# RWKV triangular solve: each doubling step's V products issued as one run with a new parity-swapped layout, with fewer evacuations and handshakes

A Trainium2 kernel in raw Bass, reviewed for correctness before it was run.

## The reference

~~~python
import math
import jax, jax.numpy as jnp
from jax import lax
import numpy as np
D_MODEL = 1024
BATCH = 1
SEQ = 256
DEPTH = 2
MEM_LEN = 256
XA_HEADS = 4
XA_HEAD_DIM = D_MODEL // XA_HEADS
D_FF = 256 * ((8 * D_MODEL // 3 + 255) // 256)
BRANCH_W = D_MODEL // 2
S5_GROUP = 16
S5_GROUPS = BRANCH_W // S5_GROUP
S5_STATE = 64
LRU_HEADS = 8
LRU_HEAD_DIM = BRANCH_W // LRU_HEADS
LRU_CONV = 4
LRU_C = 8.0
RW_HEAD_DIM = 64
RW_HEADS = BRANCH_W // RW_HEAD_DIM
RW_DECAY_RANK = 64
RW_A_RANK = 64
RW_GATE_RANK = 128
RW_COLS = 3 * BRANCH_W + RW_DECAY_RANK + RW_A_RANK + RW_GATE_RANK
N_BRANCH = 3
IN_COLS = BRANCH_W + 2 * BRANCH_W + RW_COLS + N_BRANCH * D_MODEL
IN_SPLITS = [BRANCH_W, 2 * BRANCH_W, 3 * BRANCH_W, 3 * BRANCH_W + RW_COLS]
RW_SPLITS = [BRANCH_W, 2 * BRANCH_W, 3 * BRANCH_W, 3 * BRANCH_W + RW_DECAY_RANK,
             3 * BRANCH_W + RW_DECAY_RANK + RW_A_RANK]
ALPHA = (2 * DEPTH) ** 0.25
BETA = (8 * DEPTH) ** -0.25
LN_EPS = 1e-5
RW_GN_EPS = 64e-5
kernel_name = "hybrid_s5_rglru_rwkv7_deepnorm_trunk"
F32 = jnp.float32
def layer_norm(x, g, b):
    xf = x.astype(F32)
    mu = jnp.mean(xf, -1, keepdims=True)
    var = jnp.mean(jnp.square(xf - mu), -1, keepdims=True)
    return ((xf - mu) * lax.rsqrt(var + LN_EPS) * g + b).astype(x.dtype)
def swiglu(x, wg, wu, wd):
    return (jax.nn.silu(x @ wg) * (x @ wu)) @ wd
def _lin_op(e1, e2):
    a1, b1 = e1
    a2, b2 = e2
    return a1 * a2, a2 * b1 + b2
def token_shift(z):
    return jnp.pad(z, ((0, 0), (1, 0), (0, 0)))[:, :-1]
def s5_branch(u, lam_re, lam_im, log_dt, b_re, b_im, c_re, c_im, d, glu_w1, glu_w2):
    bsz, seq, _ = u.shape
    uf = u.astype(F32).reshape(bsz, seq, S5_GROUPS, S5_GROUP)
    lam = lax.complex(lam_re.astype(F32), lam_im.astype(F32))
    dt = jnp.exp(log_dt.astype(F32))[:, None]
    lam_bar = jnp.exp(lam * dt)
    b_mat = lax.complex(b_re.astype(F32), b_im.astype(F32))
    c_mat = lax.complex(c_re.astype(F32), c_im.astype(F32))
    b_bar = ((lam_bar - 1.0) / lam)[..., None] * b_mat
    bu = jnp.einsum('bsgc,gpc->bsgp', uf.astype(jnp.complex64), b_bar)
    a_el = jnp.broadcast_to(lam_bar, (1, seq, S5_GROUPS, S5_STATE))
    _, states = lax.associative_scan(_lin_op, (a_el, bu), axis=1)
    y = jnp.real(jnp.einsum('bsgp,gcp->bsgc', states, c_mat))
    y = y + d.astype(F32).reshape(S5_GROUPS, S5_GROUP) * uf
    y = jax.nn.gelu(y.reshape(bsz, seq, BRANCH_W)).astype(u.dtype)
    return (y @ glu_w1) * jax.nn.sigmoid(y @ glu_w2)
def causal_depthwise_conv(x, w, b):
    ch = x.shape[-1]
    out = lax.conv_general_dilated(
        x, w[:, None, :].astype(x.dtype), window_strides=(1,), padding=[(LRU_CONV - 1, 0)],
        dimension_numbers=('NWC', 'WIO', 'NWC'), feature_group_count=ch)
    return out + b
def rglru_branch(zx, zy, conv_w, conv_b, wa, ba, wx, bx, lam, w_out):
    bsz, seq, _ = zx.shape
    xc = causal_depthwise_conv(zx, conv_w, conv_b)
    xh = xc.reshape(bsz, seq, LRU_HEADS, LRU_HEAD_DIM)
    gate_r = jax.nn.sigmoid((jnp.einsum('bshi,hij->bshj', xh, wa).reshape(bsz, seq, BRANCH_W) + ba).astype(F32))
    gate_i = jax.nn.sigmoid((jnp.einsum('bshi,hij->bshj', xh, wx).reshape(bsz, seq, BRANCH_W) + bx).astype(F32))
    log_a = -LRU_C * gate_r * jax.nn.softplus(-lam.astype(F32))
    a = jnp.exp(log_a)
    mult = jnp.sqrt(-jnp.expm1(2.0 * log_a))
    b_in = mult * gate_i * xc.astype(F32)
    _, h = lax.associative_scan(_lin_op, (a, b_in), axis=1)
    y = (h * jax.nn.gelu(zy.astype(F32))).astype(zx.dtype)
    return y @ w_out
def rwkv7_scan(r, w, k, v, a, b):
    bsz, _, h, n = r.shape
    def step(state, inp):
        r_t, w_t, k_t, v_t, a_t, b_t = inp
        sa = jnp.einsum('bhvk,bhk->bhv', state, a_t)
        state = (state * w_t[:, :, None, :] + sa[..., None] * b_t[:, :, None, :]
                 + v_t[..., None] * k_t[:, :, None, :])
        return state, jnp.einsum('bhvk,bhk->bhv', state, r_t)
    xs = tuple(jnp.moveaxis(t, 1, 0) for t in (r, w, k, v, a, b))
    _, ys = lax.scan(step, jnp.zeros((bsz, h, n, n), F32), xs)
    return jnp.moveaxis(ys, 0, 1)
def rwkv7_branch(z, mu, w0, w_up, a0, a_up, g_up, k_k, k_a, r_k, ln_g, ln_b, w_out):
    bsz, seq, _ = z.shape
    z = z + mu * (token_shift(z) - z)
    r, k, v, wd, ad, gd = jnp.split(z, RW_SPLITS, axis=-1)
    w_log = -jax.nn.softplus(-(w0 + jnp.tanh(wd) @ w_up).astype(F32)) - 0.5
    decay = jnp.exp(-jnp.exp(w_log))
    a = jax.nn.sigmoid((a0 + ad @ a_up).astype(F32))
    g = jax.nn.sigmoid(gd) @ g_up
    def heads(t):
        return t.astype(F32).reshape(bsz, seq, RW_HEADS, RW_HEAD_DIM)
    kk = heads(k * k_k)
    kk = kk * lax.rsqrt(jnp.sum(kk * kk, -1, keepdims=True) + 1e-12)
    k = k.astype(F32) * (1.0 + (a - 1.0) * k_a)
    rh, kh, vh, ah, wh = heads(r), heads(k), heads(v), heads(a), heads(decay)
    y = rwkv7_scan(rh, wh, kh, vh, -kk, kk * ah)
    y_mu = jnp.mean(y, -1, keepdims=True)
    y_var = jnp.mean(jnp.square(y - y_mu), -1, keepdims=True)
    y = ((y - y_mu) * lax.rsqrt(y_var + RW_GN_EPS)).reshape(bsz, seq, BRANCH_W) * ln_g + ln_b
    bonus = jnp.sum(rh * kh * r_k, -1, keepdims=True) * vh
    y = (y + bonus.reshape(bsz, seq, BRANCH_W)) * g
    return y.astype(z.dtype) @ w_out
def cross_attention(x, mem, wq, wkv, wo):
    bsz, seq, _ = x.shape
    q = (x @ wq).reshape(bsz, seq, XA_HEADS, XA_HEAD_DIM)
    k, v = jnp.split(mem @ wkv, 2, axis=-1)
    k = k.reshape(bsz, -1, XA_HEADS, XA_HEAD_DIM)
    v = v.reshape(bsz, -1, XA_HEADS, XA_HEAD_DIM)
    s = jnp.einsum('bshd,bmhd->bhsm', q, k).astype(F32) * (XA_HEAD_DIM ** -0.5)
    p = jax.nn.softmax(s, axis=-1).astype(x.dtype)
    o = jnp.einsum('bhsm,bmhd->bshd', p, v).reshape(bsz, seq, D_MODEL)
    return o @ wo
def setup_inputs(seed: int = 0) -> dict:
    key = jax.random.key(seed)
    ks = iter(jax.random.split(key, 64))
    L, D, F, W = DEPTH, D_MODEL, D_FF, BRANCH_W
    G, P, C = S5_GROUPS, S5_STATE, S5_GROUP
    def nrm(shape, scale):
        return jax.random.normal(next(ks), shape, F32) * scale
    def unif(shape, lo, hi):
        return jax.random.uniform(next(ks), shape, F32, lo, hi)
    def gain(shape):
        return 1.0 + nrm(shape, 0.02)
    lru_s = unif((L, W), 0.9, 0.999) ** (1.0 / LRU_C)
    inp = {}
    inp['x'] = nrm((BATCH, SEQ, D), 1.0)
    inp['mem'] = nrm((BATCH, MEM_LEN, D), 1.0)
    inp['ffn1_wg'] = nrm((L, D, F), D ** -0.5)
    inp['ffn1_wu'] = nrm((L, D, F), D ** -0.5)
    inp['ffn1_wd'] = nrm((L, F, D), BETA * F ** -0.5)
    inp['ln1_g'] = gain((L, D))
    inp['ln1_b'] = nrm((L, D), 0.01)
    inp['w_in'] = nrm((L, D, IN_COLS), D ** -0.5)
    inp['s5_lam_re'] = -0.5 + nrm((L, G, P), 0.01)
    inp['s5_lam_im'] = math.pi * jnp.arange(P, dtype=F32) + nrm((L, G, P), 0.01)
    inp['s5_log_dt'] = unif((L, G), math.log(1e-3), math.log(1e-1))
    inp['s5_b_re'] = nrm((L, G, P, C), (2 * C) ** -0.5)
    inp['s5_b_im'] = nrm((L, G, P, C), (2 * C) ** -0.5)
    inp['s5_c_re'] = nrm((L, G, C, P), (2 * P) ** -0.5)
    inp['s5_c_im'] = nrm((L, G, C, P), (2 * P) ** -0.5)
    inp['s5_d'] = nrm((L, W), 1.0)
    inp['s5_glu_w1'] = nrm((L, W, D), W ** -0.5)
    inp['s5_glu_w2'] = nrm((L, W, D), W ** -0.5)
    inp['lru_conv_w'] = nrm((L, LRU_CONV, W), LRU_CONV ** -0.5)
    inp['lru_conv_b'] = nrm((L, W), 0.01)
    inp['lru_wa'] = nrm((L, LRU_HEADS, LRU_HEAD_DIM, LRU_HEAD_DIM), LRU_HEAD_DIM ** -0.5)
    inp['lru_ba'] = nrm((L, W), 0.01)
    inp['lru_wx'] = nrm((L, LRU_HEADS, LRU_HEAD_DIM, LRU_HEAD_DIM), LRU_HEAD_DIM ** -0.5)
    inp['lru_bx'] = nrm((L, W), 0.01)
    inp['lru_lambda'] = jnp.log(lru_s) - jnp.log1p(-lru_s)
    inp['lru_w_out'] = nrm((L, W, D), W ** -0.5)
    inp['rw_mu'] = unif((L, RW_COLS), 0.0, 1.0)
    inp['rw_w0'] = jnp.linspace(-6.0, -1.0, W, dtype=F32) + nrm((L, W), 0.1)
    inp['rw_w_up'] = nrm((L, RW_DECAY_RANK, W), 0.1 * RW_DECAY_RANK ** -0.5)
    inp['rw_a0'] = nrm((L, W), 0.1)
    inp['rw_a_up'] = nrm((L, RW_A_RANK, W), 0.1 * RW_A_RANK ** -0.5)
    inp['rw_g_up'] = nrm((L, RW_GATE_RANK, W), RW_GATE_RANK ** -0.5)
    inp['rw_k_k'] = 0.85 + nrm((L, W), 0.02)
    inp['rw_k_a'] = gain((L, W))
    inp['rw_r_k'] = nrm((L, RW_HEADS, RW_HEAD_DIM), 0.1)
    inp['rw_ln_g'] = gain((L, W))
    inp['rw_ln_b'] = nrm((L, W), 0.01)
    inp['rw_w_out'] = nrm((L, W, D), W ** -0.5)
    inp['mix_w_out'] = nrm((L, D, D), BETA * D ** -0.5)
    inp['ln2_g'] = gain((L, D))
    inp['ln2_b'] = nrm((L, D), 0.01)
    inp['xa_wq'] = nrm((L, D, D), D ** -0.5)
    inp['xa_wkv'] = nrm((L, D, 2 * D), D ** -0.5)
    inp['xa_wo'] = nrm((L, D, D), BETA * D ** -0.5)
    inp['ln3_g'] = gain((L, D))
    inp['ln3_b'] = nrm((L, D), 0.01)
    inp['ffn2_wg'] = nrm((L, D, F), D ** -0.5)
    inp['ffn2_wu'] = nrm((L, D, F), D ** -0.5)
    inp['ffn2_wd'] = nrm((L, F, D), BETA * F ** -0.5)
    inp['ln4_g'] = gain((L, D))
    inp['ln4_b'] = nrm((L, D), 0.01)
    return inp
def reference(x, mem, ffn1_wg, ffn1_wu, ffn1_wd, ln1_g, ln1_b, w_in,
              s5_lam_re, s5_lam_im, s5_log_dt, s5_b_re, s5_b_im, s5_c_re, s5_c_im, s5_d,
              s5_glu_w1, s5_glu_w2,
              lru_conv_w, lru_conv_b, lru_wa, lru_ba, lru_wx, lru_bx, lru_lambda, lru_w_out,
              rw_mu, rw_w0, rw_w_up, rw_a0, rw_a_up, rw_g_up, rw_k_k, rw_k_a, rw_r_k,
              rw_ln_g, rw_ln_b, rw_w_out,
              mix_w_out, ln2_g, ln2_b,
              xa_wq, xa_wkv, xa_wo, ln3_g, ln3_b,
              ffn2_wg, ffn2_wu, ffn2_wd, ln4_g, ln4_b):
    bsz, seq, _ = x.shape
    for l in range(DEPTH):
        x = layer_norm(ALPHA * x + 0.5 * swiglu(x, ffn1_wg[l], ffn1_wu[l], ffn1_wd[l]), ln1_g[l], ln1_b[l])
        z = x @ w_in[l]
        z_s5, z_lx, z_ly, z_rw, z_gate = jnp.split(z, IN_SPLITS, axis=-1)
        y_s5 = s5_branch(z_s5, s5_lam_re[l], s5_lam_im[l], s5_log_dt[l], s5_b_re[l], s5_b_im[l],
                         s5_c_re[l], s5_c_im[l], s5_d[l], s5_glu_w1[l], s5_glu_w2[l])
        y_lru = rglru_branch(z_lx, z_ly, lru_conv_w[l], lru_conv_b[l], lru_wa[l], lru_ba[l],
                             lru_wx[l], lru_bx[l], lru_lambda[l], lru_w_out[l])
        y_rw = rwkv7_branch(z_rw, rw_mu[l], rw_w0[l], rw_w_up[l], rw_a0[l], rw_a_up[l], rw_g_up[l],
                            rw_k_k[l], rw_k_a[l], rw_r_k[l], rw_ln_g[l], rw_ln_b[l], rw_w_out[l])
        gates = jax.nn.sigmoid(z_gate.reshape(bsz, seq, N_BRANCH, D_MODEL))
        merged = gates[:, :, 0] * y_s5 + gates[:, :, 1] * y_lru + gates[:, :, 2] * y_rw
        x = layer_norm(ALPHA * x + merged @ mix_w_out[l], ln2_g[l], ln2_b[l])
        x = layer_norm(ALPHA * x + cross_attention(x, mem, xa_wq[l], xa_wkv[l], xa_wo[l]), ln3_g[l], ln3_b[l])
        x = layer_norm(ALPHA * x + 0.5 * swiglu(x, ffn2_wg[l], ffn2_wu[l], ffn2_wd[l]), ln4_g[l], ln4_b[l])
    return x
_drawn_inputs = setup_inputs
def setup_inputs(seed=0):
    import zlib
    import numpy as np
    out = dict(_drawn_inputs(seed))
    spreads = {}
    factors = {'ln1_b': 3.478,
     's5_lam_re': 64.0,
     's5_lam_im': 64.0,
     's5_log_dt': 64.0,
     's5_b_re': 64.0,
     's5_b_im': 64.0,
     's5_c_re': 64.0,
     's5_c_im': 64.0,
     'lru_conv_b': 8.0,
     'lru_ba': 200.0,
     'lru_bx': 64.0,
     'rw_w_up': 8.0,
     'rw_a0': 8.0,
     'rw_a_up': 8.0,
     'rw_k_k': 130.291,
     'rw_k_a': 8.0,
     'rw_ln_g': 8.0,
     'rw_ln_b': 35.707,
     'ln2_b': 3.469,
     'ln3_b': 3.683,
     'ln4_b': 3.533}
    for name, (base, spread) in spreads.items():
        noise = np.random.default_rng([zlib.crc32(name.encode()), seed]).standard_normal(out[name].shape)
        drawn = base * np.exp(spread * noise) if base else spread * noise
        out[name] = __import__('jax').numpy.asarray(drawn.astype(out[name].dtype))
    for name, factor in factors.items():
        out[name] = (out[name] * factor).astype(out[name].dtype)
    return out
~~~

## The kernel before

This version passed the check below.

Parts that the change does not touch are left out, as marked.

~~~python
from contextlib import ExitStack
import concourse.bass as bass
import numpy as np
from concourse import mybir
ALU = mybir.AluOpType
ACT = mybir.ActivationFunctionType
AX = mybir.AxisListType
F32 = mybir.dt.float32
F32R = mybir.dt.float32r
P = 128
D = 1024
T = 256
M = 256
L = 2
F = 2816
W = 512
NF = F // P
ND = D // P
NW = W // P
NT = T // P
H = T // 2
NS = 16
C = 64
NC = T // C
NQ = NW * NC
XH = 4
RW0 = 3 * W
RWT = 14
GATE0 = RW0 + RWT * P
ALPHA = (2 * L) ** 0.25
LN_EPS = 1e-5
GN_EPS = 64e-5
RAW = 6
SPLIT = 3
PIECE = 1024
HELD = 4
EDEC = float(np.exp(-0.5))
MAGIC = 1.5 * 2.0 ** 23
TWO_PI = 2.0 * np.pi
PI_A = 6.28125
PI_B = float(np.float32(TWO_PI - PI_A).view(np.uint32) & np.uint32(0xFFFFF000)) and float(
    np.array([np.float32(TWO_PI - PI_A).view(np.uint32) & np.uint32(0xFFFFF000)], np.uint32).view(np.float32)[0])
PI_C = float(TWO_PI - PI_A - PI_B)
ROWS_A = [("lam_re", NS), ("lam_im", NS), ("log_dt", NS), ("s5_d", NW), ("conv_w", 4 * NW), ("conv_b", NW),
          ("ba", NW), ("bx", NW), ("lam", NW), ("mu", RWT), ("w0", NW), ("a0", NW), ("k_k", NW), ("k_a", NW),
          ("r_k", NW), ("gn_g", NW), ("gn_b", NW)]
ROWS_B = [(f"ln{n}_{x}", ND) for n in range(4) for x in "gb"]
CONST = [("ident", P), ("heads", P), ("maskG", P), ("strictT", C), ("off1T", C)] + \
# ... lines 49 to 56 left out
CCOL, NCONST = columns(CONST)
PCOL_A, NA = columns(ROWS_A)
PCOL_B, NB = columns(ROWS_B, P)
# ... lines 60 to 102 left out
BANKS_OF = {"rowsT": 1, "memT": 4, "cT": 2, "bT": 4, "k0": 1, "s5o": 1, "g0": 2, "u0": 2, "g1": 2, "u1": 2, "z": 1, "gate": 1, "w1": 2, "w2": 2,
            "lru": 2, "rw": 2, "k": 1, "v": 1, "q": 1, "attn": 1}
NOT_WEIGHTS = ("attn", "rowsT", "cT", "bT", "k0", "s5o", "memT")
PLAN = plan()
WIDE = ("g0", "u0", "g1", "u1")
PIECES = [(kind, j, m) for kind, j in PLAN if kind not in NOT_WEIGHTS for m in range(2)]
INDEX = {x: n for n, x in enumerate(PIECES)}
PLAIN = ("w1", "w2", "lru", "rw")
POOL_LO = [("g0", 0, 0), ("g1", 0, 0), ("z", 0, 0)]
SPLIT_AT = {}
LO_AT = {}
# ... lines 114 to 118 left out
SPLITS = list(SPLIT_AT)
ROTA = [(x, b) for x in PLAN for b in range(BANKS_OF.get(x[0], 0))]
ROTA_AT = {x: n for n, x in enumerate(ROTA)}
ZORD = [x[1] for x in PLAN if x[0] == "z"]
def trunk(nc, io, consts, out):
    with ExitStack() as ctx:
# ... lines 125 to 135 left out
        def sem(name, n=None):
            s = nc.alloc_semaphore(name)
# ... lines 138 to 173 left out
        HALF_PI, TINY, GNE, NEG_HALF, LNE, ONE, ZERO = (ccol(k) for k in range(7))
# ... lines 175 to 184 left out
        BK = view(reg_a, 4096, NW, NC, 2, C)
# ... lines 186 to 194 left out
        G = view(reg_r, 0, NQ * 2, P)
        BKtok = view(reg_r, 4096, NQ, P)
        SV = view(reg_r, 6144, NC, 8, C)
        memT = [rounded("memT_hi", r_at, 0, ND, M), rounded("memT_lo", r_at, 2048, ND, M)]
# ... lines 199 to 203 left out
        V_AT = 1024 + 8 * (T + 1)
        LX_AT = 1024 + RWT * (T + 1)
# ... lines 206 to 214 left out
        W_ = view(reg_z, 1024, NQ, C)
        Y_ = view(reg_z, 2048, 2, NQ // 2, C)
        V_ = view(reg_z, 3072, 2, NQ // 2, C)
        yT = view(reg_z, 1024, NW, T)
        AR = view(work, 0, NW, NC, 2, C)
# ... lines 220 to 229 left out
        M_ = X_ = view(work, 5120, NQ, C)
# ... lines 231 to 265 left out
        sp8, sp8n, omka, alam = (small_cols(n, NW) for n in ("sp8", "sp8n", "omka", "alam"))
        pC = small_cols("pC", NQ).rearrange("p (t c) -> p t c", t=NW)
        kkn = small_cols("kkn", 2 * NT * NW)
        nmax, rsum, rinv = (small_cols(n, 2 * XH) for n in ("nmax", "rsum", "rinv"))
        assert used[0] <= 512
        banks = [ctx.enter_context(nc.psum_tensor(f"bank{b}", [P, 512], F32)) for b in range(4)]
        upper = ctx.enter_context(nc.psum_tensor("banks4to7", [P, 2048], F32))
# ... lines 273 to 281 left out
        s_pre = nc.alloc_semaphore("identity_loaded")
        s_prex = [nc.alloc_semaphore(f"x_loaded{t}") for t in range(NT)]
        s_cst = nc.alloc_semaphore("constants_loaded")
        s_preT = nc.alloc_semaphore("prologue_turned")
        s_preX = nc.alloc_semaphore("prologue_split")
        s_preA = nc.alloc_semaphore("prologue_act")
        s_preD = nc.alloc_semaphore("prologue_dve")
        s_zero = nc.alloc_semaphore("zeros_written")
        s_last = [nc.alloc_semaphore(f"last_norm_done{t}") for t in range(NT)]
        s_out = nc.alloc_semaphore("output_stored")
# ... lines 292 to 360 left out
        s_dec = sem("rwkv_decay_sums", 1)
        s_exp = sem("rwkv_exponentials", 3)
        s_rk = sem("rwkv_rk", 1)
        s_rks = sem("rwkv_rk_scaled", 4)
        s_bon = sem("rwkv_bonus_sums", 1)
        s_ops = sem("rwkv_operands", 1)
        s_tok = sem("rwkv_turned", 2)
        s_toke = sem("rwkv_turned_evac_act", 4)
        s_tokv = sem("rwkv_turned_evac_dve", 4)
        s_G = sem("rwkv_G", 4)
        s_Ge = sem("rwkv_G_masked", 8)
        s_N = sem("rwkv_N", 5)
        s_Nb = sem("rwkv_N_masked", 6)
        s_Me = sem("rwkv_N_unit_diagonal", 1)
        s_Wi = sem("rwkv_W_unit_diagonal", 1)
        s_Vi = sem("rwkv_V_unit_diagonal", 1)
        s_Y = sem("rwkv_Y", 10)
        s_Ye = sem("rwkv_Y_masked", 10)
        s_W = sem("rwkv_W_product", 8)
        s_Wa = sem("rwkv_W_evac_act", 4)
        s_Wd = sem("rwkv_W_evac_dve", 4)
        s_V = sem("rwkv_V_product", 18)
        s_Va = sem("rwkv_V_evac_act", 9)
        s_Vd = sem("rwkv_V_evac_dve", 9)
        s_U = sem("rwkv_U", 4)
        s_Ue = sem("rwkv_U_evac", 8)
        s_Sa = sem("rwkv_Sa", 4)
        s_Sae = sem("rwkv_Sa_evac", 4)
        s_Sn = sem("rwkv_state_product", 3)
        s_S = sem("rwkv_state", 3)
        s_y = sem("rwkv_y", 4)
        s_ye = sem("rwkv_y_evac", 8)
        s_mean = sem("rwkv_mean", 1)
        s_yc = sem("rwkv_centred", 1)
        s_ysq = sem("rwkv_centred_squared", 1)
        s_var = sem("rwkv_variance", 1)
        s_gnr = sem("rwkv_std", 1)
        s_yrw = sem("rwkv_gated", 1)
        s_gact = sem("gates_activated", 12)
        s_glu = sem("glu_sigmoid", 4)
        s_m = sem("merged_banks_read", 12)
        s_acc = sem("token_banks_multiplied", 12)
        s_bonr = sem("rwkv_bonus_read", 1)
        s_dtx = sem("log_dt_rows_spread", 1)
        s_zz = sem("row_zeros_written", 2)
# ... lines 406 to 485 left out
        def split_index(kind, j, m=1, ahead=0, l=None, further=True):
            i = min(SPLIT_AT[number(kind, j, m, l)] + ahead, len(SPLITS) - 1)
            if further and i + 1 < len(SPLITS) and SPLITS[i + 1] == SPLITS[i] + 1:
                i += 1
            return i
# ... lines 491 to 577 left out
        def _(pe):
# ... lines 579 to 593 left out
            def mm3(o, a, b, first, last, **kw):
                mm(o, a[0], b[0], start=first, stop=False, **kw)
                mm(o, a[0], b[1], start=False, stop=False, **kw)
                return mm(o, a[1], b[0], start=False, stop=last, **kw)
            def half_chunk(kind, j, m, src, ready=None):
                if kind in PLAIN:
                    n = number(kind, j, m)
# ... lines 601 to 617 left out
                else:
# ... lines 619 to 622 left out
                    for i, k in enumerate(range(ND) if kind == "k" else (4, 5, 0, 1, 6, 7, 2, 3)):
                        if ready is not None and i % 2 == 0:
                            ready(k // 2)
                        last = mm3(o[:, m * T:(m + 1) * T], [x[:, k, :] for x in w], [x[:, k, :] for x in src],
# ... lines 627 to 674 left out
            def token_last(kind, j, src):
                ws = [take(kind, j, m) for m in range(2)]
                for t in range(NT):
                    for h in range(2):
                        for m, w in enumerate(ws):
                            last = mm3(banks[4 + 2 * t + h][:, :], [x[:, held(kind, j) + m, t * P:(t + 1) * P] for x in src],
                                       [x[:, 0, 512 * h:512 * (h + 1)] for x in w], False, m == 1)
                            if t == 1 and h == 1:
                                last.then_inc(s_piece, 1)
                            elif m == 1:
                                last.then_inc(s_acc, 1)
            def ffn(i):
                for kind, j in ffn_items(i):
                    if kind[0] in "gu":
                        if kind == "g0" and j == 0 and layer[0] == 0:
                            first_chunk(kind, j, None)
                            pe.wait_ge(s_cst, 16)
                        elif kind[0] == "g" and j == 0:
                            first_chunk(kind, j, 2 if i else -1)
                        else:
# ... lines 695 to 704 left out
                    else:
                        if j == 0 and (i or layer[0]):
                            pe.wait_ge(*at(s_lny, 3 * NT * i))
                        pe.wait_ge(*at(s_hl, i * (NF // 2) + j + 1))
# ... lines 709 to 733 left out
            def s5_k0():
                o = claim("k0", 0)
                for t in range(NW):
                    for i in range(2):
                        for q in range(4):
                            c = slice(32 * q, 32 * q + 32)
                            last = mm(o[c, 32 * t:32 * t + 32], b_bd[i][:, t, c], view(cT, 512 * i, NW, P)[:, t, c],
                                      start=(t == 0 and i == 0), stop=(i == 1), skip_group_check=True)
                last.then_inc(s_k0, 1)
            pe.wait_ge(s_pre, 16)
# ... lines 744 to 753 left out
            for l in range(L):
# ... lines 755 to 764 left out
                def s5_in(t):
# ... lines 766 to 771 left out
                    for i in range(2):
                        for j, w in enumerate((bT1, bT)):
                            for q in range(4):
                                r = slice(32 * q, 32 * q + 32)
                                last = mm(banks[4 + q][:, H * i:H * i + H], view(w, 512 * i, NW, P)[r, t, :],
                                          zu2[r, t, :, j], start=(j == 0), stop=(j == 1))
                                if i == 1 and j == 1 and q >= 2:
                                    last.then_inc(s_bu, 1)
                def s5_out(t):
# ... lines 781 to 838 left out
                last.then_inc(s_ss, 1)
                half_chunk("gate", 1, 0, xT)
                for t in range(NW):
                    last = mm(bank(6 + t // 2, 2, T)[:, t % 2, :], ups[:, W + t * P:W + (t + 1) * P],
                              lora_in[:, 1, :], start=True, stop=True)
                last.then_inc(s_lora, 1)
                half_chunk("gate", 1, 1, xT)
                pe.wait_ge(*at(s_nrr, 1))
                for i in range(NW * NT):
# ... lines 848 to 860 left out
                pe.wait_ge(*at(s_bonr, 1))
                for q in range(NQ):
                    last = nc.tensor.transpose(banks[4 + q // 4][:, (q % 4) * P:(q % 4 + 1) * P],
                                               BK[:, q // NC, q % NC, :, :], ident)
# ... lines 865 to 868 left out
                pe.wait_ge(*at(s_tokv, 2))
                for q in range(NQ):
                    t, c = q // NC, q % NC
                    a = V_AT + t * (T + 1) + 1 + C * c - C
# ... lines 873 to 879 left out
                for g in range(2):
# ... lines 881 to 883 left out
                    last.then_inc(s_lg, 1)
                half_chunk("w1", 1, 0, zu)
                for g in range(4):
                    if g == 0:
                        pe.wait_ge(*at(s_lga, 8))
                    if g == 2:
                        half_chunk("w1", 1, 1, zu)
                    if g >= 2:
                        pe.wait_ge(*at(s_Ge, 2 * (g - 1)))
# ... lines 893 to 902 left out
                pe.wait_ge(*at(s_Ge, 6))
                for q in range(0, NQ, 2):
                    for par, qp in ((0, 0), (1, 1), (0, 1), (1, 0)):
                        last = turned_product(par, q + qp, banks[4 + par][C * qp:C * qp + C, q // 2 * C:q // 2 * C + C])
                last.then_inc(s_N, 1)
                half_chunk("w2", 1, 0, zu)
                pe.wait_ge(*at(s_Ge, 8))
                pe.wait_ge(*at(s_Nb, 2))
                for q in range(NQ):
                    for par in range(2):
                        last = turned_product(par, q, banks[6 - 2 * par + q // 8][C * par:C * par + C,
                                                                                 (q % 8) * C:(q % 8 + 1) * C])
                        if q == NQ - 1:
                            last.then_inc(s_N, 1)
                half_chunk("w2", 1, 1, zu)
                pe.wait_ge(*at(s_Nb, 4))
                for q in range(NQ):
                    for par in range(2):
                        r = slice(C * par, C * par + C)
                        last = mm(banks[6 - 2 * par + q // 8][r, (q % 8) * C:(q % 8 + 1) * C],
                                  AR[r, q // NC, q % NC, 0, :], BK[r, q // NC, q % NC, 0, :], start=True, stop=True)
                        if q == NQ - 1:
                            last.then_inc(s_N, 1)
                gate(4)
                fill = [("gate", 5, xT), ("gate", 6, xT), ("gate", 7, xT), ("lru", 0, ly), ("lru", 1, ly)]
                ORDER = ((0, 0), (1, 1), (0, 1), (1, 0))
                def solve_Y():
                    for k in range(NQ // 2):
                        for par, qp in ORDER:
                            r, q = slice(C * par, C * par + C), 2 * k + qp
                            last = mm(banks[4 + par][C * qp:C * qp + C, k * C:k * C + C], M_[r, q, :], W_[r, q, :],
                                      start=True, stop=True)
                            if k == NQ // 2 - 1 and (par, qp) in ORDER[2:]:
                                last.then_inc(s_Y, 1)
                def solve_W():
                    for k in range(NQ // 2):
                        for par, qp in ORDER:
                            r = slice(C * qp, C * qp + C)
                            last = mm(banks[6 + qp][C * par:C * par + C, k * C:k * C + C], V_[r, par, k, :],
                                      Y_[r, par, k, :], start=True, stop=True)
                            if k == NQ // 2 - 1 and (par, qp) in ORDER[2:]:
                                last.then_inc(s_W, 1)
                def solve_V(par):
                    for k in range(NQ // 2):
                        for qp in range(2):
                            r = slice(C * qp, C * qp + C)
                            last = mm(banks[4 + 2 * par + qp][r, k * C:k * C + C], Y_[r, par, k, :], V_[r, par, k, :],
                                      start=True, stop=True)
                            if k == NQ // 2 - 1:
                                last.then_inc(s_V, 1)
                def solve_last():
                    for k in range(NQ // 2):
                        for par, qp in ORDER:
                            r = slice(C * qp, C * qp + C)
                            last = mm(banks[6 + qp][C * par:C * par + C, k * C:k * C + C], Y_[r, par, k, :],
                                      V_[r, par, k, :], start=True, stop=True)
                            if k == NQ // 2 - 1 and (par, qp) in ORDER[2:]:
                                last.then_inc(s_V, 1)
                for i in range(5):
                    if i == 3:
                        pe.wait_ge(*at(s_yl, NW))
                    if i == 0:
                        pe.wait_ge(*at(s_Me, 1))
                        pe.wait_ge(*at(s_Wi, 1))
                    else:
                        pe.wait_ge(*at(s_Va, 2 * i - 1))
                        pe.wait_ge(*at(s_Vd, 2 * i - 1))
                    solve_Y()
                    kind, j, src = fill[i]
                    half_chunk(kind, j, 0, src)
                    pe.wait_ge(*at(s_Ye, 2 * i + 2))
                    if i == 0:
                        pe.wait_ge(*at(s_Vi, 1))
                    else:
                        pe.wait_ge(*at(s_Va, 2 * i))
                        pe.wait_ge(*at(s_Vd, 2 * i))
                    if i == 4:
                        solve_last()
                        half_chunk(kind, j, 1, src)
                    else:
                        solve_W()
                        solve_V(0)
                        half_chunk(kind, j, 1, src)
                        pe.wait_ge(*at(s_Wa, i + 1))
                        pe.wait_ge(*at(s_Wd, i + 1))
                        solve_V(1)
                pe.wait_ge(*at(s_Va, 9))
                pe.wait_ge(*at(s_Vd, 9))
                for c in range(NC):
                    for h in range(8):
                        t, par = h // 2, h % 2
                        q = t * NC + c
                        r = slice(C * par, C * par + C)
                        last = mm(banks[4 + par][r, t * C:(t + 1) * C], G[:, 2 * q + par, 0:C], SV[:, c, h, :],
                                  start=(t == 0), stop=(c == 0), skip_group_check=True)
                    if c >= 1:
                        pe.wait_ge(*at(s_S, c))
                        for h in range(8):
                            t, par = h // 2, h % 2
                            r = slice(C * par, C * par + C)
                            last = mm(banks[4 + par][r, t * C:(t + 1) * C], AR[r, t, c, 0, :], S0[c % 2][r, t, :],
                                      start=False, stop=True, skip_group_check=True)
                    last.then_inc(s_U, 1)
                    half_chunk("gate", 8 + c, 0, xT)
                    pe.wait_ge(*at(s_Ue, 2 * (c + 1)))
                    for h in range(8):
                        t, par = h // 2, h % 2
                        r = slice(C * par, C * par + C)
                        last = mm(banks[6 + par][0:C, 256 + t * C:256 + (t + 1) * C], X_[r, t * NC + c, :],
                                  Usb[r, t, :], start=True, stop=True)
                    last.then_inc(s_Sa, 1)
                    half_chunk("gate", 8 + c, 1, xT)
                    pe.wait_ge(*at(s_Sae, c + 1))
                    if c < NC - 1:
# ... lines 1017 to 1050 left out
                def memory_values(j):
                    o = claim("v", j)
                    for m in range(2):
                        w = take("v", j, m)
                        for t in range(2):
                            for k in range(ND // 2):
                                last = mm3(o[:, t * 256:(t + 1) * 256],
                                           [x[:, ND // 2 * m + k, t * P:(t + 1) * P] for x in memT],
                                           [x[:, k, :] for x in w], m == 0 and t == 0 and k == 0,
                                           m == 1 and k == ND // 2 - 1, skip_group_check=True)
                        last.then_inc(s_piece, 1)
                by_channel("k", 0, memT, lambda b: pe.wait_ge(*at(s_memTl, b + 1)))
# ... lines 1063 to 1136 left out
        def _(act):
# ... lines 1138 to 1141 left out
            def hi_to(kind, j, m=1, ahead=0, l=None, further=True):
                while hi_at[0] <= split_index(kind, j, m, ahead, l, further):
# ... lines 1144 to 1146 left out
                    loaded(act, SPLITS[i])
                    st.mark(f(hi_flat(i), raw_flat(SPLITS[i]), ACT.Copy), s_hi)
                    hi_at[0] += 1
            def normalise(n, t):
                if t == 1:
                    act.wait_ge(*at(s_lnc, n + 1))
                    act.wait_ge(*at(s_lnr, NT * n + 2))
                    x = xtok[:, 1, 0:512]
                    st.mark(f(x, x, ACT.Copy, scale=rstd[1]), s_lnxa)
                    return
                act.wait_ge(*at(s_lnb, n + 1))
# ... lines 1158 to 1173 left out
            def hidden_hi(i, j):
# ... lines 1175 to 1178 left out
                at_j = held("d", j)
                st.mark(f(hT[0][:, at_j:at_j + 2, :].rearrange("p a t -> p (a t)"), htmp[j % 2], ACT.Copy), s_hh)
            def rotation(q, *piece):
                act.wait_ge(*at(s_rot, 4 * q + 1))
# ... lines 1183 to 1187 left out
            for b in range(2):
                act.wait_ge(s_preT, 3 + b)
                f(xT[0][:, 2 * b:2 * b + 2, :], bank(4 + b, 2, T), ACT.Copy).then_inc(s_preA, 1)
            for l in range(L):
                layer[0] = l
# ... lines 1193 to 1205 left out
                def prep_evac(kind, bs):
                    for b in bs:
                        o = banks[rota(kind, 0, b)][:, :]
                        act.wait_ge(*at(s_bcT, b + 1 + (2 if kind == "bT" else 0)))
                        if kind == "bT":
                            ins = f(view(bT if b < 2 else bT1, 512 * (b % 2), 512), o, ACT.Copy)
                        else:
                            ins = f(view(cT, 512 * b, 512), o, ACT.Copy, scale=-1.0 if b else 1.0)
                            if b == 0:
                                ins = f(cN[0].rearrange("p t c -> p (t c)"), o, ACT.Copy, scale=-1.0)
                        st.mark(ins, s_bce)
                steps = {2: [prep1], 4: [prep2, prep3], 5: [lambda: rotation(0, "u0", 5, 0)],
# ... lines 1218 to 1247 left out
                for j in ZORD:
                    hi_to("z", j, ahead=1)
                    done_chunk(act, "z", j)
                    func = ACT.Gelu_apprx_tanh if j in (4, 5) else ACT.Copy
                    st.mark(f(dst[j], bank(rota("z", j), 2, T), func), s_z)
                    if j == ZORD[10]:
# ... lines 1254 to 1256 left out
                    if j == ZORD[0]:
                        act.wait_ge(*at(s_k0, 1))
                        st.mark(f(k0T.rearrange("p t c -> p (t c)"), banks[rota("k0", 0)][:, 0:P], ACT.Copy), s_bce)
                hi_to("gate", 0)
                act.wait_ge(*at(s_kk, 1))
# ... lines 1262 to 1277 left out
                for t in range(NW):
                    st.mark(f(rk[:, t, :], rk[:, t, :], ACT.Copy, scale=pc("r_k", t)), s_rks)
                act.wait_ge(*at(s_dec, 1))
                st.mark(f(eN, dec, ACT.Exp, scale=EDEC), s_exp)
# ... lines 1282 to 1284 left out
                for h in range(2):
                    st.mark(f(gRW[:, 2 * h:2 * h + 2, :], bank(6 + h, 2, T), ACT.Copy), s_lora_a)
                hi_to("gate", 2)
                hi_to("gate", 3, 0)
# ... lines 1289 to 1300 left out
                for b in range(2):
                    st.mark(f(BKtok[:, 4 * b:4 * b + 4, :], bank(4 + b, 4, P), ACT.Copy), s_toke)
                act.wait_ge(*at(s_tok, 2))
                for b in range(2):
                    st.mark(f(SV[C:P, :, 2 * b:2 * b + 2, :], bank(4 + b, 4, 2, C)[C:P], ACT.Copy), s_toke)
                glu_sigmoid(0)
                hi_to("gate", 4, 0, further=False)
                for g in range(2):
                    act.wait_ge(*at(s_lg, g + 1))
                    for t in range(NW):
                        st.mark(f((a_, gi_)[g][:, t, :], bank(4 + 2 * g + t // 2, 2, T)[:, t % 2, :], ACT.Sigmoid,
                                  bias=pc("bx" if g else "ba", t)), s_lga)
                act.wait_ge(*at(s_lga, 4))
                for t in range(NW):
                    st.mark(f(th_[:, t, :], a_[:, t, :], ACT.Tanh, scale=sp8[:, t:t + 1]), s_lth)
                act.wait_ge(*at(s_lth, 4))
                for t in range(NW):
                    st.mark(f(a_[:, t, :], a_[:, t, :], ACT.Exp, scale=sp8n[:, t:t + 1]), s_lga)
                hi_to("gate", 4)
                act.wait_ge(*at(s_lq, 1))
                st.mark(f(th_, th_, ACT.Sqrt), s_lm)
                glu_sigmoid(1)
                hi_to("gate", 5, 0)
                gate_evac(4)
                for i in range(5):
                    if i < 3:
                        hi_to("gate", 5 + i)
                    if i == 4:
                        act.wait_ge(*at(s_V, 17))
                        st.mark(f(X_[:, 1::2, :], bank(7, 8, C), ACT.Copy), s_Va)
                        break
                    act.wait_ge(*at(s_W, 2 * i + 1))
                    st.mark(f(W_[:, 1::2, :], bank(7, 8, C), ACT.Copy), s_Wa)
                    act.wait_ge(*at(s_V, 4 * i + 1))
                    st.mark(f(V_[0:C, 0], bank(4, 8, C)[0:C], ACT.Copy), s_Va)
                    if i < 2:
                        hi_to("gate", 6 + i, 0)
                    if i < 3:
                        gate_evac(5 + i)
                    act.wait_ge(*at(s_V, 4 * i + 3))
                    st.mark(f(V_[0:C, 1], bank(6, 8, C)[0:C], ACT.Copy), s_Va)
                    if i == 3:
                        hi_to("gate", 8)
                for c in range(NC):
                    hi_to("gate", 8 + c)
                    act.wait_ge(*at(s_Sa, c + 1))
                    for par in range(2):
                        ins = f(SV[0:C, c, par::2, :], bank(6 + par, 2, NW, C)[0:C, 1], ACT.Copy)
                    st.mark(ins, s_Sae)
                    hi_to("gate", 8 + c, ahead=1)
                    gate_evac(8 + c)
                    if c == 0:
                        done_chunk(act, "lru", 1)
                        act.dma_start(memtok, io["mem"][0].rearrange("(t p) d -> p t d", p=P)).then_inc(s_memld, 16)
                    act.wait_ge(*at(s_y, c + 1))
                    for par in range(2):
                        r = slice(C * par, C * par + C)
                        st.mark(f(yT[r, :, C * c:C * c + C], bank(5 - par, 2, NW, C)[r, 1], ACT.Copy), s_ye)
                hi_to("k", 0)
                for b in range(4):
                    act.wait_ge(*at(s_memT, b + 1))
                    st.mark(f(memT[0][:, 2 * b:2 * b + 2, :], bank(rota("memT", 0, b), 2, M), ACT.Copy), s_memTe)
                def k_evac(j):
                    done_chunk(act, "k", j)
                    st.mark(f(kmT[:, 2 * j:2 * j + 2, :], bank(rota("k", j), 2, M), ACT.Copy), s_kv)
                def v_evac(j):
                    done_chunk(act, "v", j)
                    st.mark(f(vm[:, :, 256 * j:256 * j + 256], bank(rota("v", j), 2, 256), ACT.Copy), s_kv)
                def merged_hi(j):
                    act.wait_ge(*at(s_m, 8 + j + 1))
                    st.mark(f(merged_r[0][:, 2 * j:2 * j + 2, :], merged[:, 2 * j:2 * j + 2, :], ACT.Copy), s_mh)
                act.wait_ge(*at(s_yc, 1))
                st.mark(f(wk[1], wk[0], ACT.Square), s_ysq)
# ... lines 1374 to 1412 left out
                def q_evac(j):
                    done_chunk(act, "q", j)
                    st.mark(f(qT[:, 2 * j:2 * j + 2, :], bank(rota("q", j), 2, T), ACT.Copy), s_q)
                def p_evac(h):
                    act.wait_ge(*at(s_pT, h + 1))
                    st.mark(f(attn_pT[:, h, :, :], bank(rota("attn", h), 2, T), ACT.Copy), s_pTe)
                def o_hi(h):
                    act.wait_ge(*at(s_o, h + 1))
                    st.mark(f(oT[0][:, 2 * h:2 * h + 2, :], bank(rota("attn", h), 2, T), ACT.Copy), s_oh)
                hi_to("q", 1, 0)
                q_evac(0)
# ... lines 1424 to 1467 left out
        def _(dve):
# ... lines 1469 to 1480 left out
            def ln(n, kind, j, scale, after, within=(), between=(), halfway=()):
                if n or layer[0]:
                    dve.wait_ge(*at(s_xg, max(4 * n - 2, 0)))
                for t in range(NT):
# ... lines 1485 to 1498 left out
                    if t == 0:
                        for piece in halfway:
                            lo_to(*piece, further=False)
                if not (n == 3 and layer[0] == L - 1):
                    x = xtok[:, 1, 0:512]
                    st.mark(ts(x, x, mv[1][:, 0:1], None, ALU.subtract), s_lnc)
                for piece in within:
                    lo_to(*piece, further=False)
                dve.wait_ge(*at(s_lnr, NT * n + NT))
                if n == 3 and layer[0] == L - 1:
                    st.then(ts(xtok[:, 1, :], xtok[:, 1, :], mv[1][:, 0:1], rstd[1], ALU.subtract, ALU.mult))
                    return
# ... lines 1511 to 1647 left out
            for l in range(L):
# ... lines 1649 to 1667 left out
                def s5_half(t, b, piece):
# ... lines 1669 to 1674 left out
                    st.then(tt(s5m[:, 1], src, sn, ALU.mult), s_fwd)
                    if b == 1 and t >= 2:
                        s5_skip(t - 2)
                    tt(s5w[:, :, 0, :], s5m[:, 0, :, 0, :], s5m[:, 1, :, 1, :], ALU.add)
# ... lines 1679 to 1838 left out
                def masked(name, par):
                    m = const(name)[C * par:C * par + C]
                    return upper[C * par:C * par + C, 1024 - 1024 * par:2048 - 1024 * par]\
                        .rearrange("p (q c) -> p q c", q=NQ), m.unsqueeze(1).to_broadcast([C, NQ, C])
                eye = const("eye2").unsqueeze(1).to_broadcast([P, NQ, C])
                dve.wait_ge(*at(s_N, 1))
                for par in range(2):
                    st.mark(tt(V_[:, par], bank(4 + par, 8, C),
                               const("off1T").unsqueeze(1).to_broadcast([P, NQ // 2, C]), ALU.mult), s_Nb)
                merge(2)
                for par in range(2):
                    dve.wait_ge(*at(s_N, 2 + par))
                    st.mark(tt(M_[C * par:C * par + C], *masked("strictT", par), ALU.mult), s_Nb)
                lo_to("gate", 4, 0, further=False)
                dve.wait_ge(*at(s_Nb, 4))
                st.mark(tt(M_, M_, eye, ALU.add), s_Me)
                lo_to("gate", 4, further=False)
                merge(3)
                for par in range(2):
                    dve.wait_ge(*at(s_N, 4 + par))
                    st.mark(tt(W_[C * par:C * par + C], *masked("off1", par), ALU.mult), s_Nb)
                dve.wait_ge(*at(s_Nb, 6))
                st.then(tt(W_, W_, eye, ALU.add), s_Wi)
                lo_to("gate", 5, 0, further=False)
                V16 = V_.rearrange("p a k c -> p (a k) c")
                st.then(tt(V16, V16, eye, ALU.add), s_Vi)
                dve.wait_ge(*at(s_lm, 1))
                st.then(tt(gi_, gi_, th_, ALU.mult))
                for i in range(5):
                    m = const(f"off{2 << i}").unsqueeze(1).to_broadcast([P, NQ // 2, C])
                    for par in range(2):
                        dve.wait_ge(*at(s_Y, 2 * i + par + 1))
                        st.mark(tt(Y_[:, par], bank(4 + par, 8, C), m, ALU.mult), s_Ye)
                    if i < 3:
                        lo_to("gate", 5 + i, further=False)
                    if i == 4:
                        lo_to("gate", 8, further=False)
                    if i < 2:
                        lru(2 * i)
                        lru(2 * i + 1)
                    if i == 4:
                        dve.wait_ge(*at(s_V, 18))
                        st.mark(v.tensor_copy(X_[:, 0::2, :], bank(6, 8, C)), s_Vd)
                        for k in range(4, 8):
                            merge(k)
                        break
                    dve.wait_ge(*at(s_W, 2 * i + 2))
                    st.mark(v.tensor_copy(W_[:, 0::2, :], bank(6, 8, C)), s_Wd)
                    dve.wait_ge(*at(s_V, 4 * i + 2))
                    st.mark(v.tensor_copy(V_[C:P, 0], bank(5, 8, C)[C:P]), s_Vd)
                    if i < 2:
                        lo_to("gate", 6 + i, 0, further=False)
                    dve.wait_ge(*at(s_V, 4 * i + 4))
                    st.mark(v.tensor_copy(V_[C:P, 1], bank(7, 8, C)[C:P]), s_Vd)
                for c in range(NC):
                    dve.wait_ge(*at(s_U, c + 1))
                    for par in range(2):
                        r = slice(C * par, C * par + C)
                        st.mark(v.tensor_copy(Usb[r], bank(4 + par, 2, NW, C)[r, 0]), s_Ue)
                    lo_to("gate", 8 + c, further=False)
                    if c < NC - 1:
                        dve.wait_ge(*at(s_Sn, c + 1))
                        pcb = pC[:, :, c:c + 1].to_broadcast([P, NW, C])
                        src, new = bank(7, 2, NW, C)[:, 0], S0[(c + 1) % 2]
                        if c:
                            st.then(tt(new, src, S0[c % 2], ALU.add))
                            st.then(tt(new, new, pcb, ALU.mult), s_S)
                        else:
                            st.then(tt(new, src, pcb, ALU.mult), s_S)
                        lo_to("gate", 9 + c, 0, further=False)
                lo_to("k", 0)
                dve.wait_ge(*at(s_mean, 1))
                yc, sd = wk[0], wk[2]
                def mem_lo(b):
                    dve.wait_ge(*at(s_memTe, b + 1))
# ... lines 1914 to 2003 left out
        def _(pool):
# ... lines 2005 to 2009 left out
            def ln(n, first=None):
                final = n == 3 and layer[0] == L - 1
                if first:
                    piece_lo(*first)
# ... lines 2014 to 2099 left out
N_PAR_DMA = len(ROWS_A) + len(ROWS_B)
_INS = ['x', 'mem', 'ffn1_wg', 'ffn1_wu', 'ffn1_wd', 'ln1_g', 'ln1_b', 'w_in', 's5_lam_re', 's5_lam_im', 's5_log_dt',
# ... lines 2102 to 2105 left out
def kernel(**inputs):
# ... lines 2107 to 2110 left out
    for name in _INS:
        a = np.ascontiguousarray(inputs[name])
        arrays[f"in_{name}_dram"] = a
        io[name] = nc.dram_tensor(f"in_{name}_dram", a.shape, mybir.dt.from_np(a.dtype), kind="ExternalInput").ap()
    c = constants()
    arrays["constants_dram"] = c
    consts = nc.dram_tensor("constants_dram", c.shape, F32, kind="ExternalInput").ap()
    out = nc.dram_tensor("out_0_dram", (1, T, D), F32, kind="ExternalOutput").ap()
# ... lines 2119 to 2122 left out
~~~

## The change

The blocked inversion in the RWKV branch used to compute its V product in two halves, one per head parity, with a handshake between them and four half-height evacuations per step. The change issues all 32 V products together into banks 4 and 5, with row tile `f` feeding bank `4 + f` and head parity 1 landing on the opposite partition half. ScalarE and VectorE then each drain one full 128-partition bank per step. The helpers `parity` and `held_V` follow the resulting swap of odd and even blocks, which cancels by the last step.

~~~diff
--- before.py
+++ after.py
@@ -378,11 +378,11 @@
         s_Ye = sem("rwkv_Y_masked", 10)
         s_W = sem("rwkv_W_product", 8)
         s_Wa = sem("rwkv_W_evac_act", 4)
         s_Wd = sem("rwkv_W_evac_dve", 4)
-        s_V = sem("rwkv_V_product", 18)
-        s_Va = sem("rwkv_V_evac_act", 9)
-        s_Vd = sem("rwkv_V_evac_dve", 9)
+        s_V = sem("rwkv_V_product", 10)
+        s_Va = sem("rwkv_V_evac_act", 5)
+        s_Vd = sem("rwkv_V_evac_dve", 5)
         s_U = sem("rwkv_U", 4)
         s_Ue = sem("rwkv_U_evac", 8)
         s_Sa = sem("rwkv_Sa", 4)
         s_Sae = sem("rwkv_Sa_evac", 4)
@@ -925,70 +925,68 @@
                             last.then_inc(s_N, 1)
                 gate(4)
                 fill = [("gate", 5, xT), ("gate", 6, xT), ("gate", 7, xT), ("lru", 0, ly), ("lru", 1, ly)]
                 ORDER = ((0, 0), (1, 1), (0, 1), (1, 0))
-                def solve_Y():
+                def parity(par, f, i):
+                    return f ^ (i & 1) if par else f
+                def solve_Y(i):
                     for k in range(NQ // 2):
-                        for par, qp in ORDER:
-                            r, q = slice(C * par, C * par + C), 2 * k + qp
-                            last = mm(banks[4 + par][C * qp:C * qp + C, k * C:k * C + C], M_[r, q, :], W_[r, q, :],
+                        for par, f in ORDER:
+                            r, q = slice(C * par, C * par + C), 2 * k + parity(par, f, i)
+                            w = 2 * k + (parity(par, f, 1) if par and i else f)
+                            last = mm(banks[4 + par][C * f:C * f + C, k * C:k * C + C], M_[r, q, :], W_[r, w, :],
                                       start=True, stop=True)
-                            if k == NQ // 2 - 1 and (par, qp) in ORDER[2:]:
+                            if k == NQ // 2 - 1 and (par, f) in ORDER[2:]:
                                 last.then_inc(s_Y, 1)
-                def solve_W():
+                def held_V(par, f, k, i):
+                    return V_[C * f:C * f + C, (f ^ par) if i else par, k, :]
+                def solve_W(i):
                     for k in range(NQ // 2):
-                        for par, qp in ORDER:
-                            r = slice(C * qp, C * qp + C)
-                            last = mm(banks[6 + qp][C * par:C * par + C, k * C:k * C + C], V_[r, par, k, :],
-                                      Y_[r, par, k, :], start=True, stop=True)
-                            if k == NQ // 2 - 1 and (par, qp) in ORDER[2:]:
+                        for par, f in ORDER:
+                            last = mm(banks[6 + f][C * par:C * par + C, k * C:k * C + C], held_V(par, f, k, i),
+                                      Y_[C * f:C * f + C, par, k, :], start=True, stop=True)
+                            if k == NQ // 2 - 1 and (par, f) in ORDER[2:]:
                                 last.then_inc(s_W, 1)
-                def solve_V(par):
+                def solve_V(i):
                     for k in range(NQ // 2):
-                        for qp in range(2):
-                            r = slice(C * qp, C * qp + C)
-                            last = mm(banks[4 + 2 * par + qp][r, k * C:k * C + C], Y_[r, par, k, :], V_[r, par, k, :],
-                                      start=True, stop=True)
-                            if k == NQ // 2 - 1:
+                        for par, f in ORDER:
+                            to = f ^ par
+                            last = mm(banks[4 + f][C * to:C * to + C, k * C:k * C + C], Y_[C * f:C * f + C, par, k, :],
+                                      held_V(par, f, k, i), start=True, stop=True)
+                            if k == NQ // 2 - 1 and (par, f) in ORDER[2:]:
                                 last.then_inc(s_V, 1)
                 def solve_last():
                     for k in range(NQ // 2):
-                        for par, qp in ORDER:
-                            r = slice(C * qp, C * qp + C)
-                            last = mm(banks[6 + qp][C * par:C * par + C, k * C:k * C + C], Y_[r, par, k, :],
-                                      V_[r, par, k, :], start=True, stop=True)
-                            if k == NQ // 2 - 1 and (par, qp) in ORDER[2:]:
+                        for par, f in ORDER:
+                            last = mm(banks[6 + f][C * par:C * par + C, k * C:k * C + C], Y_[C * f:C * f + C, par, k, :],
+                                      held_V(par, f, k, 4), start=True, stop=True)
+                            if k == NQ // 2 - 1 and (par, f) in ORDER[2:]:
                                 last.then_inc(s_V, 1)
                 for i in range(5):
                     if i == 3:
                         pe.wait_ge(*at(s_yl, NW))
                     if i == 0:
                         pe.wait_ge(*at(s_Me, 1))
                         pe.wait_ge(*at(s_Wi, 1))
                     else:
-                        pe.wait_ge(*at(s_Va, 2 * i - 1))
-                        pe.wait_ge(*at(s_Vd, 2 * i - 1))
-                    solve_Y()
+                        pe.wait_ge(*at(s_Wa, i))
+                        pe.wait_ge(*at(s_Wd, i))
+                        pe.wait_ge(*at(s_Va, i))
+                        pe.wait_ge(*at(s_Vd, i))
+                    solve_Y(i)
                     kind, j, src = fill[i]
                     half_chunk(kind, j, 0, src)
                     pe.wait_ge(*at(s_Ye, 2 * i + 2))
                     if i == 0:
                         pe.wait_ge(*at(s_Vi, 1))
-                    else:
-                        pe.wait_ge(*at(s_Va, 2 * i))
-                        pe.wait_ge(*at(s_Vd, 2 * i))
                     if i == 4:
                         solve_last()
-                        half_chunk(kind, j, 1, src)
                     else:
-                        solve_W()
-                        solve_V(0)
-                        half_chunk(kind, j, 1, src)
-                        pe.wait_ge(*at(s_Wa, i + 1))
-                        pe.wait_ge(*at(s_Wd, i + 1))
-                        solve_V(1)
-                pe.wait_ge(*at(s_Va, 9))
-                pe.wait_ge(*at(s_Vd, 9))
+                        solve_W(i)
+                        solve_V(i)
+                    half_chunk(kind, j, 1, src)
+                pe.wait_ge(*at(s_Va, 5))
+                pe.wait_ge(*at(s_Vd, 5))
                 for c in range(NC):
                     for h in range(8):
                         t, par = h // 2, h % 2
                         q = t * NC + c
@@ -1325,21 +1323,19 @@
                 for i in range(5):
                     if i < 3:
                         hi_to("gate", 5 + i)
                     if i == 4:
-                        act.wait_ge(*at(s_V, 17))
+                        act.wait_ge(*at(s_V, 9))
                         st.mark(f(X_[:, 1::2, :], bank(7, 8, C), ACT.Copy), s_Va)
                         break
                     act.wait_ge(*at(s_W, 2 * i + 1))
                     st.mark(f(W_[:, 1::2, :], bank(7, 8, C), ACT.Copy), s_Wa)
-                    act.wait_ge(*at(s_V, 4 * i + 1))
-                    st.mark(f(V_[0:C, 0], bank(4, 8, C)[0:C], ACT.Copy), s_Va)
+                    act.wait_ge(*at(s_V, 2 * i + 1))
+                    st.mark(f(V_[:, 1], bank(5, 8, C), ACT.Copy), s_Va)
                     if i < 2:
                         hi_to("gate", 6 + i, 0)
                     if i < 3:
                         gate_evac(5 + i)
-                    act.wait_ge(*at(s_V, 4 * i + 3))
-                    st.mark(f(V_[0:C, 1], bank(6, 8, C)[0:C], ACT.Copy), s_Va)
                     if i == 3:
                         hi_to("gate", 8)
                 for c in range(NC):
                     hi_to("gate", 8 + c)
@@ -1876,21 +1872,19 @@
                     if i < 2:
                         lru(2 * i)
                         lru(2 * i + 1)
                     if i == 4:
-                        dve.wait_ge(*at(s_V, 18))
+                        dve.wait_ge(*at(s_V, 10))
                         st.mark(v.tensor_copy(X_[:, 0::2, :], bank(6, 8, C)), s_Vd)
                         for k in range(4, 8):
                             merge(k)
                         break
                     dve.wait_ge(*at(s_W, 2 * i + 2))
                     st.mark(v.tensor_copy(W_[:, 0::2, :], bank(6, 8, C)), s_Wd)
-                    dve.wait_ge(*at(s_V, 4 * i + 2))
-                    st.mark(v.tensor_copy(V_[C:P, 0], bank(5, 8, C)[C:P]), s_Vd)
+                    dve.wait_ge(*at(s_V, 2 * i + 2))
+                    st.mark(v.tensor_copy(V_[:, 0], bank(4, 8, C)), s_Vd)
                     if i < 2:
                         lo_to("gate", 6 + i, 0, further=False)
-                    dve.wait_ge(*at(s_V, 4 * i + 4))
-                    st.mark(v.tensor_copy(V_[C:P, 1], bank(7, 8, C)[C:P]), s_Vd)
                 for c in range(NC):
                     dve.wait_ge(*at(s_U, c + 1))
                     for par in range(2):
                         r = slice(C * par, C * par + C)
~~~

## The check

The check is the build for the chip, then a run in the instruction-level simulator with its race detector on. The run must end, and the outputs must be finite and agree with the reference within bounds. The ways it can end:

A. it passes
B. a data race: two accesses to the same memory (SBUF, PSUM or DRAM) that nothing orders, a PSUM bank conflict among them
C. a semaphore race: a wait that different increments can meet, or an increment or clear that is not ordered with a wait and can change what the wait sees
D. deadlock or hang: instructions wait on each other for ever, whether the build finds the cycle, the simulator stops, or the run times out
E. NaN or inf turns up in an output or on the way
F. wrong values: finite, but they differ from the reference by more than the check allows
G. a read of memory that was never written or still holds another tile's data, or an access out of bounds
H. the build refuses the kernel: no space, an operand or instruction that the hardware rules do not allow, or a check of the builder such as low-precision accumulation
I. the chip stops the program with an error

## The review, before the run

**Layout.** After a step, `V_[:, f]` comes from bank `4 + f`, whose row half is `to = f ^ par`. The entry at rows x, index f therefore belongs to par = x ^ f. `held_V` reads rows f at index `f ^ par`, which gives the right par.

For par 1 in step i, `Y_` rows f hold block parity `f ^ (i & 1)`. `W_` slot s, left by step i-1, holds `s ^ ((i-1) & 1)`. Reading s = f ^ 1 gives `f ^ (i & 1)`, the same block that `M_` supplies. `V_` index f ^ 1 gives the same block. Step 0 uses the unswapped forms. Step 4 is even, so `X_[:, 1::2]` from bank 7 and `X_[:, 0::2]` from bank 6 are in natural order. The layout is safe.

**Counts.** s_V rises by 2 in each of steps 0 to 3 and by 2 in `solve_last`, 10 in all. The waits are 2i+1, 2i+2, 9 and 10. s_Va and s_Vd each reach 4+1 = 5. s_Wa and s_Wd reach 4, and PE waits for i up to 4. All match the declared totals. Each semaphore has a single incrementing engine.

**PSUM.**
- In `solve_V`, row tile f always writes bank `4 + f`, so different row tiles never share a bank.
- Banks 4 and 5 are rewritten only after `s_Ye, 2 * i + 2`. The next `solve_Y` waits for s_Va and s_Vd.
- Banks 6 and 7 are guarded by the s_Wa and s_Wd waits at the top of the next step.
- The increments fire on the k = 7 products of `ORDER[2:]`. The first is (par 0, f 1), which finishes bank 5 (or 7). The second is (1, 0), which finishes bank 4 (or 6). Each reader's wait covers the bank it reads.

**Deadlock.** ACT and DVE drain W and V before `gate_evac` and the later splits. PE's second `half_chunk` needs nothing that comes after those drains. No cycle was found.

**SBUF reuse of `V_`.** This deserves the least trust. The evacuations write back into the tile the products read. ACT does:

`act.wait_ge(*at(s_V, 2 * i + 1))`
`st.mark(f(V_[:, 1], bank(5, 8, C), ACT.Copy), s_Va)`

The value 2i+1 is raised by the (par 0, f 1, k 7) matmul. One matmul of `solve_V` still follows it: (par 1, f 0, k 7). Its moving operand is `held_V(1, 0, 7, i)`. At i = 0 this is `V_[0:C, par = 1, 7, :]`. At i = 1 to 3 it is `V_[0:C, 0 ^ 1 = 1, 7, :]`. Every time it reads partitions 0 to 63 of `V_[:, 1]`, block 7, which ACT's copy overwrites.

ACT knows only that the preceding matmul completed. The last read is covered by 2i+2, and ACT does not wait for that. The wait proves bank 5 is complete but does not prove `V_[:, 1]` is free. ACT's earlier s_W wait covers only older products.

The old code avoided this. ACT wrote `V_[0:C, par]` after the f = 0 product, and the one product left read `V_[C:P, par]`. The new full-height write loses that separation. DVE's write of `V_[:, 0]` waits for 2i+2 and is safe.

The copy's latency may let the short last matmul finish first, so values could survive, but nothing orders the two accesses. ACT should wait for `2 * i + 2`.

**Other buffers.** DVE rewrites `Y_` only after the next s_Y, so after the V reads. `W_` is rewritten after `solve_Y` has finished. `X_` aliases `M_`, whose last read precedes `solve_last`. Tile positions, shapes and the ≤512-column limit are legal. Nothing unwritten is read.

Chances: A 7%, B 86%, C 2%, D 1%, E 0.5%, F 2%, G 0.5%, H 0.7%, I 0.3%.
Forecast: B

## The result

The version failed with a data race.

~~~text
RaceCondition: Single-core race (core 0)
WRITE(region_z_56) without proper synchronization with prior op READ(region_z_56) which is PE instruction #2551, but this WRITE is only synchronized with PE instructions through #2550.
Prior Instruction I-3973 :  PE Matmult out=[dt.float32@banks4to7_set+131520:[[2048, 64], [1, 64]]] in=[dt.float32@region_z_56_set+4032:[[6688, 64], [1, 64]], dt.float32@region_z_56_set+3008:[[6688, 64], [1, 64]]] start_tensor_calc=True stop_tensor_calc=True tile_size=(64, 64) tile_position=(0, 64)  update:S[rwkv_V_product]++1
Current Instruction I-13564 : ACT Activation wait:S[rwkv_V_product]>=1 out=[dt.float32@region_z_56_set+3584:[[6688, 128], [1, 512]]] in=[dt.float32@banks4to7_set+512:[[2048, 128], [1, 512]], 0, 1, 0] func=ActivationFunctionType.Copy  update:S[rwkv_V_evac_act]++1
~~~

## The repair

A later version passed the same check. Against the failing version:

~~~diff
--- before.py
+++ after.py
@@ -1323,19 +1323,19 @@
                 for i in range(5):
                     if i < 3:
                         hi_to("gate", 5 + i)
                     if i == 4:
                         act.wait_ge(*at(s_V, 9))
                         st.mark(f(X_[:, 1::2, :], bank(7, 8, C), ACT.Copy), s_Va)
                         break
                     act.wait_ge(*at(s_W, 2 * i + 1))
                     st.mark(f(W_[:, 1::2, :], bank(7, 8, C), ACT.Copy), s_Wa)
-                    act.wait_ge(*at(s_V, 2 * i + 1))
+                    act.wait_ge(*at(s_V, 2 * i + 2))
                     st.mark(f(V_[:, 1], bank(5, 8, C), ACT.Copy), s_Va)
                     if i < 2:
                         hi_to("gate", 6 + i, 0)
                     if i < 3:
                         gate_evac(5 + i)
                     if i == 3:
                         hi_to("gate", 8)
                 for c in range(NC):
                     hi_to("gate", 8 + c)
~~~

## Why

The fault is ScalarE's wait before it refills `V_`:

`act.wait_ge(*at(s_V, 2 * i + 1))`
`st.mark(f(V_[:, 1], bank(5, 8, C), ACT.Copy), s_Va)`

`solve_V(i)` issues its products in `ORDER = ((0, 0), (1, 1), (0, 1), (1, 0))`. It increments `s_V` on the last two of them at k = 7. The first increment, to 2i+1, comes from (par 0, f 1), and the second, to 2i+2, from (par 1, f 0). The value 2i+1 does show that bank 5 is complete, because that product is the last one to write it. It leaves (par 1, f 0, k 7) unordered against ScalarE.

That last product takes `held_V(1, 0, 7, i)` as its moving operand. `held_V` selects index `(f ^ par) if i else par`, which is 1 in every trip. The operand is therefore partitions 0 to 63 of `V_[:, 1]`, block 7. ScalarE's copy overwrites all 128 partitions of `V_[:, 1]`.

The tool's operands match this:
- `V_` starts at column 3072 of its region and each index holds 8 × 64 = 512 columns, so `V_[:, 1]` starts at 3584. Block 7 starts at 3584 + 448 = 4032, the first input printed for the matmul.
- The other input, 3008, is `Y_[:, 1]` block 7: 2048 + 512 + 448.
- The output, 131520 = 64 × 2048 + 448, is bank 4, partition 64, block 7. That is `to = 0 ^ 1 = 1` with f = 0.
- The write is at 3584, 128 partitions by 512 columns, and reads from offset 512, which is bank 5. Its wait is `>=1`, which is 2i+1 at i = 0 in the first layer.

So ScalarE was ordered after PE #2550 but not after #2551. By issue order #2550 should be (par 0, f 1, k 7); the message does not print that instruction.

The earlier version used an early increment safely. ScalarE wrote `V_[0:C, par]` after the qp = 0 product, and the one product of that call still to come read `V_[C:P, par]`. The new version moved to full-height writes and a swapped layout. It kept a wait that covers the bank but no longer covers the tile being overwritten.

The repair changes one line, `2 * i + 1` to `2 * i + 2`. That value is raised by the last product of `solve_V(i)`, so every read of `V_` in the step precedes the copy. This is a real ordering and a cure, and it covers trips 0 to 3 in both layers because the line sits in the loop. VectorE already waited for 2i+2 before writing `V_[:, 0]`. The i = 4 wait on 9 was rightly left alone: that copy writes `X_`, and the product still to come reads only `Y_` and `V_`. The parity helpers, the new layout, the totals 10, 5 and 5, and the removal of the handshakes were kept, and that version passed.

The tool reports one pair only. That the other trips had the same gap follows from the code. Whether any value would have come out wrong is not shown.

## On a chip

On a chip the order is equally unenforced, since engines run in parallel unless a semaphore joins them (the Trainium skill, "Trainium Architecture — The Big Picture"), so block 7 of the operand could be overwritten while it is being read. Actual harm looks unlikely: if the copy goes through its columns in order at the 0.833 ns per element given in the Trainium skill's "ScalarE: Activation LUTs", it needs about 370 ns to reach column 448, while the 64-column product follows directly behind the one that raised the semaphore. This is an estimate from those pages and the code, and no chip run is shown.

## The review in hindsight

The review was right on both the letter and the line. The deciding step was to ask what still runs after the increment that ScalarE waits for: "One matmul of `solve_V` still follows it: (par 1, f 0, k 7)." It then evaluated `held_V(1, 0, 7, i)` for i = 0 and for i = 1 to 3, and found partitions 0 to 63 of `V_[:, 1]`, block 7. The tool's offset 4032 is that block.

It treated the two duties of the wait separately: "The wait proves bank 5 is complete but does not prove `V_[:, 1]` is free." It also compared the old half-height write, which explains why an early wait had been safe before. Its proposed change, waiting for `2 * i + 2`, is the repair that later passed.

The finding that the layout, the counts and the `X_` copy were sound is borne out by the repaired version, which kept them and passed. No real flaw stands out.

## What to carry to other kernels

An evacuation that writes back into a tile the products read has at least two dependencies: the bank it reads must be complete, and every product that reads the destination must be done. Check the wait value against both, by listing the products that come, in program order, after the one whose increment meets it, and the slices they read. Do this again whenever a change widens an evacuation or permutes a layout, because an early wait may have been safe only through disjoint partitions.
